# A change to a kernel

A Trainium2 kernel in raw Bass. Each change is traced through the code before it is run; then its result is given, and at the end why.

## The inputs

From the reference program:

~~~python
D_MODEL = 1024
BATCH = 1
SEQ = 256
DEPTH = 2
N_MIXERS = 2
N_CONV_LAYERS = (DEPTH + 1) // 2
N_ATTN_LAYERS = DEPTH // 2
D_FF = 2816
CONV_WIDTH = 31
N_HEADS = 16
HEAD_DIM = D_MODEL // N_HEADS
D_ATTN = N_HEADS * HEAD_DIM
BLOCK_Q = 128
RMS_EPS = 1e-6
LN_EPS = 1e-5
_first_inputs = first_inputs
_narrow_inputs = first_inputs
DEPTH_2 = 1
MLA_HEADS = 8
MLA_NOPE = 128
MLA_ROPE = 64
MLA_V = 128
Q_LORA = 384
KV_LORA = 256
MOBA_HEADS = 8
MOBA_HD = 128
MOBA_BLOCK = 256
MOBA_TOPK = 3
MOBA_QCHUNK = 32
Q_BLOCK = 128
CONV_W = 3
ROPE_THETA = 10000.0
EPS = 1e-6
NEG = -1e30
N_BRANCH = 2
OFF_QLAT = 0
OFF_KVLAT = OFF_QLAT + Q_LORA
OFF_KPE = OFF_KVLAT + KV_LORA
OFF_MOBA = OFF_KPE + MLA_ROPE
OFF_GATE = OFF_MOBA + 3 * MOBA_HEADS * MOBA_HD
IN_COLS = OFF_GATE + N_BRANCH * D_MODEL
F32 = jnp.float32
DEPTH_3 = 1
ATT_HEADS = 8
ATT_HEAD_DIM = 64
ATT_QK_WIDTH = ATT_HEADS * 2 * ATT_HEAD_DIM
ATT_V_WIDTH = ATT_HEADS * 2 * ATT_HEAD_DIM
SSD_EXPAND = 2
SSD_HEAD_DIM = 64
def setup_inputs(seed=0):
    out = dict(first_inputs(seed))
    for name, value in second_inputs(seed + 1).items():
        if name != "x":
            out[name + "_2"] = value
    for name, value in third_inputs(seed + 2).items():
        if name != "x":
            out[name + "_3"] = value
    return out
def setup_inputs(seed=0):
    import zlib
    import numpy as np
    out = dict(_drawn_inputs(seed))
    spreads = {}
    factors = {'attn_norm_2': 8.0,
     'b_gate_2': 8.0,
     'q_norm_2': 8.0,
     'w_uq_2': 8.0,
     'kv_norm_2': 8.0,
     'w_o_mla_2': 2.685,
     'w_o_moba_2': 2.929,
     'ffn_norm_2': 8.0,
     'conv_b_2': 8.0,
     'conv_b_3': 3.359,
     'ssd_norm_w_3': 3.728,
     'lambda_q1_3': 3.079,
     'lambda_k1_3': 3.336,
     'lambda_q2_3': 3.204,
     'lambda_k2_3': 5.418,
     'subln_w_3': 8.0,
     'norm_ffn_w_3': 2.777,
     'b_group_router_3': 5.216,
     'b_expert_router_3': 8.0,
     'final_norm_w_3': 2.75}
    for name, (base, spread) in spreads.items():
        noise = np.random.default_rng([zlib.crc32(name.encode()), seed]).standard_normal(out[name].shape)
        drawn = base * np.exp(spread * noise) if base else spread * noise
        out[name] = jnp.asarray(drawn.astype(out[name].dtype))
    for name, factor in factors.items():
        out[name] = (out[name] * factor).astype(out[name].dtype)
    return out
~~~

## The kernel

This version passes the check below. Parts that the changes do not touch are left out, as marked.

~~~python
from contextlib import ExitStack
import numpy as np
import concourse.bass as bass
from concourse import mybir
P = 128
T = 2
S = T * P
DM = 1024
KC = DM // P
FF = 2816
FC = FF // P
NSLOT = 4
# ... lines 13 to 86 left out
class Chain:
# ... lines 88 to 93 left out
    def __call__(self, ins, done=None):
        sem = done if done is not None else self.sem
        ins.then_inc(sem, 1)
        if self.loop is None:
# ... lines 98 to 124 left out
        self.both = sb("both", [P, 2 * S])
# ... lines 126 to 136 left out
        self.bank = ps("bank", [P, 8, 512])
# ... lines 138 to 402 left out
        for bank, of in ((5, self.fsq(0)), (4, self.sq(0))):
# ... lines 404 to 1045 left out
        for c, taps, bank in ((6, range(self.TAPS), 4), (7, range(self.TAPS), 5),
                              (5, range(self.TAPS - self.SHARED, self.TAPS), 6)):
# ... lines 1048 to 1162 left out
class Heads(Stage):
# ... lines 1164 to 1184 left out
    def project_qk(self, pe, g, bank=0):
# ... lines 1186 to 1207 left out
    def h_waits(self, pe, c):
        norm = self.norm
        if self.h is self.k.hR:
# ... lines 1211 to 1216 left out
    def copy_v(self, out):
        k, nc = self.k, self.k.nc
        if self.h is not k.hR:
# ... lines 1220 to 1469 left out
class Roped(Softmax):
# ... lines 1471 to 1477 left out
    def front(self, pe, g):
        self.project_qk(pe, g, self.qk_bank(g))
        if g == 0 and self.h is self.k.hR:
            self.norm.sum(pe)
        if g == 1 and self.h is self.k.hR:
# ... lines 1483 to 1497 left out
    def take_back(self, act, g, chain):
        if g == 0 and self.h is self.k.hR:
# ... lines 1500 to 1718 left out
        bank = self.qk_bank(g)
# ... lines 1720 to 2104 left out
        chain(nc.scalar.activation(self.scratch(128, 64), self.scratch(64, 64), ACT.Exp, scale=-1.0))
        chain(nc.scalar.activation(self.scratch(128, 64), self.scratch(128, 64), ACT.Ln, bias=1.0), self.log_ready)
# ... lines 2107 to 2451 left out
        both = self.at(self.BOTH, 64)
# ... lines 2453 to 2455 left out
class Route(Stage):
# ... lines 2457 to 2461 left out
    def name_sems(self, sem):
# ... lines 2463 to 2466 left out
        self.row_ready = sem("row_ready")
# ... lines 2468 to 2470 left out
        self.eid_ready = sem("eid_ready")
# ... lines 2472 to 2488 left out
    def pe(self, pe):
# ... lines 2490 to 2498 left out
        nc.tensor.transpose(k.bank[0:1, 4, P:2 * P], k.small[:, 0:1], k.c("ident")).then_inc(self.row_ready, 1)
        pe.wait_ge(self.list_ready, 2)
        nc.tensor.transpose(k.bank[0:1, 4, 2 * P:3 * P], k.small[:, 2:3], k.c("ident")).then_inc(self.row_ready, 1)
# ... lines 2502 to 2507 left out
        last.then_inc(self.row_ready, 1)
    def act(self, act, chain):
# ... lines 2510 to 2514 left out
        act.wait_ge(self.eid_ready, 1)
        act.wait_ge(self.experts.xs_taken, KC)
        self.experts.take_window(act, slice(0, 1)).then_inc(self.experts.xg_ready, 1)
        act.wait_ge(self.row_ready, 3)
        chain(nc.scalar.activation(k.drow[:, :], k.bank[:, 5, :], ACT.Copy), self.rows_taken)
        chain(nc.scalar.activation(k.wrow[:, :], k.bank[:, 6, :], ACT.Copy), self.rows_taken)
    def dve(self, dve, chain):
        k, nc = self.k, self.k.nc
        v = nc.vector
        sm, wk = k.small, k.wk
        def tt(out, a, b, op, done=None):
            chain(v.tensor_tensor(out, a, b, op), done)
        def cols(a, n):
            return sm[:, a:a + n]
        def bc(ap, n):
            return ap.rearrange("p (t n) -> p t n", n=1).to_broadcast([P, T, n])
        def iota(n):
            return k.c("iota")[:, 0:n].rearrange("p (t n) -> p t n", t=1).to_broadcast([P, T, n])
        def first_max(src, n, mx, oh, scr):
            chain(v.tensor_reduce(mx, src, AX, ALU.max))
            tt(scr, src, bc(mx, n), ALU.is_equal)
            chain(v.scalar_tensor_tensor(scr, scr, -256.0, iota(n), ALU.mult, ALU.add))
            chain(v.tensor_reduce(cols(30, 2), scr, AX, ALU.min))
            tt(oh, scr, bc(cols(30, 2), n), ALU.is_equal)
        dve.wait_ge(self.k.w_used, self.used(0))
        logits = wk[:, 0:144].rearrange("p (t n) -> p t n", t=T)
        a = ROW["b_group_router_3"][0]
        assert ROW["b_expert_router_3"][0] == a + 8
        bias = k.row[:, a:a + 72]
        psum = k.bank[:, 5, 0:144].rearrange("p (t n) -> p t n", t=T)
        gl, el = logits[:, :, 0:8], logits[:, :, 8:72]
        for t in range(T):
            chain(v.scalar_tensor_tensor(logits[:, t, :], psum[:, t, :], k.ss[:, 6 + t:7 + t], bias, ALU.mult, ALU.add))
        gsel = wk[:, 160:176].rearrange("p (t n) -> p t n", t=T)
        gscr = wk[:, 176:192].rearrange("p (t n) -> p t n", t=T)
        first_max(gl, 8, cols(4, 2), gsel, gscr)
        ge = wk[:, 300:316].rearrange("p (t n) -> p t n", t=T)
        tt(ge, gl, bc(cols(4, 2), 8), ALU.subtract)
        chain(v.tensor_scalar(gscr, gsel, -1.0, 1e30, ALU.add, ALU.mult))
        for t in range(T):
            e4 = el[:, t, :].rearrange("p (g e) -> p g e", g=8)
            tt(e4, e4, gscr[:, t, :].rearrange("p (g e) -> p g e", e=1).to_broadcast([P, 8, 8]), ALU.add)
        scr = wk[:, 400:528].rearrange("p (t n) -> p t n", t=T)
        first_max(el, 64, cols(6, 2), k.oh[:, 0, :, :], scr)
        chain(v.scalar_tensor_tensor(el, k.oh[:, 0, :, :], -3e30, el, ALU.mult, ALU.add))
        first_max(el, 64, cols(8, 2), k.oh[:, 1, :, :], scr)
        tt(k.oh[:, 2, :, :], k.oh[:, 0, :, :], k.oh[:, 1, :, :], ALU.add, self.oh_ready)
        tt(cols(20, 2), cols(8, 2), cols(6, 2), ALU.subtract, self.exp_in)
        dve.wait_ge(self.rank_ready, 1)
        cnt = k.bank[:, 7, 0:64]
        zero = wk[:, 928:992]
        chain.mark(v.memset(zero, 0.0))
        guess = self.experts.guess
        both, second = guess.at(guess.BOTH, 64), guess.at(guess.SECOND, 64)
        def every(row):
            return row.rearrange("p (t n) -> p t n", t=1).to_broadcast([P, T, NEXP])
        rank = k.bank[:, 6, 0:128].rearrange("p (t n) -> p t n", t=T)
        slots = wk[:, 800:928].rearrange("p (t n) -> p t n", t=T)
        ranks = k.drow[:, 0:128].rearrange("p (t n) -> p t n", t=T)
        tokens, counts = wk[:, 528:592], k.drow[:, 128:192]
        chain.mark(v.tensor_copy(ranks, rank))
        chain(v.tensor_copy(counts, cnt))
        chain(v.tensor_tensor_scan(tokens, counts, zero, 0.0, ALU.add, ALU.add))
        tt(tokens, tokens, counts, ALU.subtract)
        tt(slots, every(tokens), ranks, ALU.add)
        for c in range(2):
            tt(scr, slots, k.oh[:, c, :, :], ALU.mult)
            chain(v.tensor_reduce(k.pslot[:, 2 * c:2 * c + 2], scr, AX, ALU.add))
        self.experts.select(chain)
        of = wk[:, 464:528]
        for n, oh in enumerate((guess.at(guess.FIRST, 64), second)):
            tt(of, tokens, oh, ALU.mult)
            chain(v.tensor_reduce(cols(14 + n, 1), of, AX, ALU.add))
        chain(v.tensor_copy(k.first[0:1, 0:2], cols(14, 2)[0:1, :]), self.eid_ready)
        nb, end, big = wk[:, 600:664], wk[:, 664:728], wk[:, 728:792]
        chain(v.scalar_tensor_tensor(nb, counts, 0.5, guess.at(guess.NEITHER, 64), ALU.is_gt, ALU.mult))
        for n in range(1, S // SLOTS):
            chain(v.scalar_tensor_tensor(nb, counts, n * SLOTS + 0.5, nb, ALU.is_gt, ALU.add))
        chain(v.tensor_tensor_scan(end, nb, zero, 0.0, ALU.add, ALU.add))
        chain(v.tensor_scalar(big, end, k.c("row"), None, ALU.is_le))
        chain(v.tensor_reduce(cols(1, 1), big, AX, ALU.add))
        chain(v.tensor_scalar(cols(0, 1), cols(1, 1), float(NEXP - 1), None, ALU.min), self.list_ready)
# ... lines 2597 to 2604 stand in the diff
        tt(first, big, end, ALU.mult)
        chain(v.tensor_reduce(cols(3, 1), first, AX, ALU.max))
        tt(cols(3, 1), k.c("row"), cols(3, 1), ALU.subtract)
        chain(v.scalar_tensor_tensor(cols(2, 1), cols(3, 1), float(SLOTS), cols(2, 1), ALU.mult, ALU.add))
        tt(nb, end, nb, ALU.subtract)
        chain(v.tensor_scalar(of, nb, k.c("row"), None, ALU.is_le))
        tt(of, of, big, ALU.subtract)
        tt(of, of, both, ALU.mult)
        chain(v.tensor_reduce(cols(3, 1), of, AX, ALU.add))
        chain(v.scalar_tensor_tensor(cols(2, 1), cols(3, 1), float(SLOTS), cols(2, 1), ALU.mult, ALU.add))
        chain(v.tensor_scalar(cols(2, 1), cols(2, 1), float(2 * S), None, ALU.min), self.list_ready)
        base, shift = wk[:, 200:264], wk[:, 320:384]
        tt(base, nb, both, ALU.subtract)
        chain(v.tensor_scalar(base, base, float(SLOTS), 2.0 * SLOTS, ALU.mult, ALU.add))
        tt(shift, base, both, ALU.mult)
        chain(v.scalar_tensor_tensor(shift, second, float(SLOTS), shift, ALU.mult, ALU.subtract))
        tt(slots, every(base), ranks, ALU.add)
        chain(v.scalar_tensor_tensor(scr, ranks, SLOTS - 0.5, every(shift), ALU.is_lt, ALU.mult))
        tt(slots, slots, scr, ALU.add)
        for c in range(2):
            tt(scr, slots, k.oh[:, c, :, :], ALU.mult)
            chain(v.tensor_reduce(k.dest[:, 2 * c:2 * c + 2], scr, AX, ALU.add))
        dve.wait_ge(self.exp_out, 1)
        chain(v.tensor_reduce(cols(10, 2), ge, AX, ALU.add))
        chain(v.tensor_scalar(cols(12, 2), cols(20, 2), 1.0, None, ALU.add))
# ... lines 2630 to 2635 stand in the diff
    PIECES = 3
    fence = False
    def name_sems(self, sem):
        self.sel_ready = sem("sel_ready")
        self.xs_made = sem("xs_made")
        self.xs_taken = sem("xs_taken")
        self.xg_ready = sem("xg_ready")
        self.silu_ready = sem("silu_ready")
        self.hid_ready = sem("hid_ready")
        self.ht_ready = sem("ht_ready")
        self.ht_taken = sem("ht_taken")
        self.y_taken = sem("y_taken")
        self.gw_ready = sem("gw_ready")
        self.put_done = sem("put_done")
        self.tail_chain = sem("tail_chain")
    def rounds(self, eng, less=0):
        return eng.value_load(self.k.rounds[0:1, 2 - less:3 - less], min_val=1, max_val=NBLK // 2)
    WIDE = 2 * S + SLOTS
    XS, XG, Y, SI, HI, HT, GW, TM, G = 1024, 5632, 6144, 6656, 7168, 7424, 7680, 7936, 8192
    GATE, UP, TURN, DOWN = 7, 4, (4, 6), 5
    def __init__(self, k, name, route):
        super().__init__(k, name)
        self.route = route
        self.guess = Guess(k)
        self.half_loaded = k.sem("half_loaded")
    def at_block(self, i, per, h, c):
        per2 = 2 * per
        return per * h + (c - per) if i is None else i * per2 + (per * (h + 1) + c)
    def landing(self, n):
        if n >= NSLOT:
            return (self.half_loaded, 0) if n == NSLOT else (self.k.ext_loaded, 32)
        n = (self.u0 + n) % NSLOT
        return self.k.w_loaded[n], (self.u0 - n + NSLOT - 1) // NSLOT * UNIT_INC
    def arrived(self, eng, i, h, n):
        sem, count = self.landing(self.SLOT[3 * h + n])
        eng.wait_ge(sem, count + 16 * h if i is None else i * 16 + (count + 16 * (h + 1)))
    def freed(self, i, h, n):
        return self.at_block(i, 3, h, self.u0 + NSLOT + n)
    def w(self, base, n):
        return self.k.wk[:, base:base + n]
    SLOT = (1, 2, 3, 5, 4, 0)
    def piece(self, h, n):
        k, n = self.k, self.SLOT[3 * h + n]
        if n == NSLOT:
            return k.big[:, KC:, :].rearrange("p c n -> p (c n)")
        return k.ext[:, :] if n > NSLOT else k.ring[:, (self.u0 + n) % NSLOT, :]
    def sorted_rows(self):
        return self.w(self.XS, KC * self.WIDE).rearrange("p (c n) -> p c n", c=KC)
    def window(self):
        return self.w(self.XG, KC * SLOTS).rearrange("p (c n) -> p c n", c=KC)
    def load(self, sp, e, i, h, guessed=False):
        gate, up = (self.k.arg[name][0][bass.ds(e, 1), :, :].rearrange("e (p a) n -> p (e a n)", p=P)
                    for name in ("w_expert_gate_3", "w_expert_up_3"))
        down = self.k.arg["w_expert_down_3"][0][bass.ds(e, 1), :, :].rearrange("e (m p a) n -> p (e m) (a n)", m=2, p=P)
        for n, w in enumerate((gate, up, down)):
            if not guessed:
                sp.wait_ge(self.k.w_used, self.freed(i, h, n + 1))
            elif self.SLOT[3 * h + n] <= NSLOT:
                sp.wait_ge(self.k.w_used, self.u0 + 1 + self.SLOT[3 * h + n] % NSLOT)
            to = self.piece(h, n)
            sp.dma_start(to if n < 2 else to.rearrange("p (m n) -> p m n", m=2), w).then_inc(self.landing(self.SLOT[3 * h + n])[0], 16)
    def sp(self, sp):
        k = self.k
        sp.wait_ge(self.guess.ready, 1)
        for h in (1, 0):
            self.load(sp, sp.value_load(k.gid[0:1, 1 - h:2 - h], min_val=0, max_val=NEXP - 1), None, h, guessed=True)
        sp.wait_ge(self.route.eid_ready, 2)
        self.load(sp, sp.value_load(k.eid[0:1, 0:1], min_val=0, max_val=NEXP - 1), None, 1)
        with sp.Fori(0, self.rounds(sp, 1)) as i:
            for h in range(2):
                self.load(sp, sp.value_load(k.eid[0:1, bass.ds(i * 2 + (1 + h), 1)], min_val=0, max_val=NEXP - 1), i, h)
    def gather(self, pe):
        k, nc = self.k, self.k.nc
        pe.wait_ge(self.route.norm.xn_ready, 1)
        pe.wait_ge(self.sel_ready, 1)
        for c in range(KC):
            if c >= 3:
                pe.wait_ge(self.xs_taken, c - 2)
            for t in range(T):
                last = nc.tensor.matmul(k.bank[:, 5 + c % 3, :], k.xn[:, t, c * P:(c + 1) * P], self.w(self.G + t * 512, 512),
                                        start=t == 0, stop=t == 1)
            last.then_inc(self.xs_made, 1)
    def take_sorted(self, act):
        k, nc = self.k, self.k.nc
        for c in range(KC):
            act.wait_ge(self.xs_made, c + 1)
            nc.scalar.activation(self.sorted_rows()[:, c, 0:2 * S], k.bank[:, 5 + c % 3, :], ACT.Copy,
                                 scale=k.p("norm_ffn_w_3 by row", c)).then_inc(self.xs_taken, 1)
    def put(self, pe, final=False):
        k, nc = self.k, self.k.nc
        gw, y = self.w(self.GW, S), self.w(self.Y, 512)
        for n in range(4):
            r = slice((n % 2) * SLOTS, (n % 2 + 1) * SLOTS)
            last = nc.tensor.matmul(k.bank[:, n, :], gw[r, (n // 2) * P:(n // 2 + 1) * P], y[r, :], start=False, stop=True,
                                    skip_group_check=True)
            if final:
                last.then_inc(self.put_done, 1)
        if not final:
            last.then_inc(self.put_done, 1)
    def pe(self, pe):
        self.block(pe, None, 1)
        n = self.rounds(pe)
        with pe.Fori(0, n) as i:
            for h in range(2):
                self.block(pe, i, h)
        pe.wait_ge(self.y_taken, n * 2 + 1)
        pe.wait_ge(self.gw_ready, n * 2 + 1)
        self.put(pe, final=True)
    def block(self, pe, i, h):
        k, nc = self.k, self.k.nc
        ident = k.c("ident")
        xg, hid, ht = self.w(self.XG, KC * SLOTS), self.w(self.HI, 256), self.w(self.HT, 256)
        pe.wait_ge(self.xg_ready, self.at_block(i, 1, h, 1))
        for j, bank in enumerate((self.GATE, self.UP)):
            self.arrived(pe, i, h, j)
            if i is None and j == 1:
                pe.wait_ge(self.route.eid_ready, 3)
            for c in range(KC):
                for m in range(2):
                    last = nc.tensor.matmul(k.bank[m * SLOTS:(m + 1) * SLOTS, bank, 0:256], xg[:, c * SLOTS:(c + 1) * SLOTS],
# ... lines 2756 to 2765 stand in the diff
        pe.wait_ge(self.hid_ready, self.at_block(i, 1, h, 1))
        for c in range(4):
            r = slice((c // 2) * SLOTS, (c // 2 + 1) * SLOTS)
            last = nc.tensor.transpose(k.bank[:, self.TURN[c // 2], (c % 2) * SLOTS:(c % 2 + 1) * SLOTS], hid[r, (c % 2) * P:(c % 2 + 1) * P],
                                       ident[r, r])
        last.then_inc(self.ht_ready, 1)
        pe.wait_ge(self.ht_taken, self.at_block(i, 1, h, 1))
        self.arrived(pe, i, h, 2)
        for c in range(4):
            for m in range(2):
                a = c * DM + m * 512
                last = nc.tensor.matmul(k.bank[m * SLOTS:(m + 1) * SLOTS, self.DOWN, :], ht[:, c * SLOTS:(c + 1) * SLOTS],
                                        self.piece(h, 2)[:, a:a + 512], start=c == 0, stop=c == 3)
        last.then_inc(k.w_used, 1)
    def take_window(self, act, index):
        first = act.value_load(self.k.first[0:1, index], min_val=0, max_val=2 * S)
        return self.k.nc.scalar.activation(self.window(), self.sorted_rows()[:, :, bass.ds(first, SLOTS)], ACT.Copy)
    def act(self, act, chain):
        k, nc = self.k, self.k.nc
        def block(i, h):
            act.wait_ge(k.w_used, self.freed(i, h, 1))
            nc.scalar.activation(self.w(self.SI, 256), k.bank[:, self.GATE, 0:256], ACT.Silu).then_inc(self.silu_ready, 1)
            act.wait_ge(k.w_used, self.freed(i, h, 2))
            self.take_window(act, slice(1, 2) if i is None else bass.ds(i * 2 + (h + 2), 1)).then_inc(self.xg_ready, 1)
            act.wait_ge(self.ht_ready, self.at_block(i, 1, h, 1))
            nc.scalar.activation(pair(self.w(self.HT, 256)), k.bank[:, self.TURN[0]:self.TURN[1] + 1:2, 0:P], ACT.Copy).then_inc(self.ht_taken, 1)
            act.wait_ge(k.w_used, self.freed(i, h, 3))
            nc.scalar.activation(self.w(self.Y, 512), k.bank[:, self.DOWN, :], ACT.Copy).then_inc(self.y_taken, 1)
        act.wait_ge(self.route.eid_ready, 3)
        block(None, 1)
        n = self.taken = self.rounds(act)
        with act.Fori(0, n) as i:
            for h in range(2):
                block(i, h)
    def select(self, chain):
        k, v = self.k, self.k.nc.vector
        chain.mark(v.memset(self.sorted_rows()[:, :, 2 * S:], 0.0))
        for t in range(T):
            g = self.w(self.G + t * 512, 512)
            chain(v.tensor_scalar(g, k.c("iota"), k.pslot[:, t:t + 1], None, ALU.is_equal))
            chain(v.scalar_tensor_tensor(g, k.c("iota"), k.pslot[:, 2 + t:3 + t], g, ALU.is_equal, ALU.add),
                  self.sel_ready if t else None)
    def dve(self, dve, chain):
        k, nc = self.k, self.k.nc
        v = nc.vector
        part, gw, tm = k.pslot[:, 4:5], self.w(self.GW, S), self.w(self.TM, S)
        def block(i, h):
            dve.wait_ge(self.silu_ready, self.at_block(i, 1, h, 1))
            dve.wait_ge(k.w_used, self.freed(i, h, 2))
            by_row = self.w(self.HI, 256).rearrange("q (a p) -> q p a", a=2)
            up, gate = (ap.rearrange("q (p a) -> q p a", a=2) for ap in (k.bank[:, self.UP, 0:256], self.w(self.SI, 256)))
            chain(v.tensor_tensor(by_row, up, gate, ALU.mult), self.hid_ready)
            if i is not None:
                dve.wait_ge(self.put_done, self.at_block(i, 1, h, 0))
            chain(v.scalar_tensor_tensor(gw, k.drow[:, 0:S], part, k.wrow[:, 0:S], ALU.is_equal, ALU.mult))
            chain(v.scalar_tensor_tensor(tm, k.drow[:, S:2 * S], part, k.wrow[:, S:2 * S], ALU.is_equal, ALU.mult))
            chain(v.tensor_scalar(part, part, float(SLOTS), None, ALU.add))
            chain(v.tensor_tensor(gw, gw, tm, ALU.add), self.gw_ready)
        chain(v.tensor_copy(part, k.c("slot")))
        dve.wait_ge(self.route.rows_taken, 2)
        block(None, 1)
        n = self.rounds(dve)
        with dve.Fori(0, n) as i:
            chain.enter(i, 6, [(self.hid_ready, 2), (self.gw_ready, 2)])
            for h in range(2):
                block(i, h)
        chain.leave(n)
        chain.sem = self.tail_chain
        self.final.variance(dve, chain, 0)
def first_block(k):
    a, big, plan = k.arg, k.big, []
    def ffn(i, n, g):
        norm = Norm(k, f"n{i}{n}", ("norm_g", g * KC))
        up = norm.up = SevenUp(k, f"up{i}{n}", norm, a["ffn_w_in"][i, n])
        beside = [Angles(k, "ang")] if g == 0 else []
        up.down = SevenDown(k, f"dn{i}{n}", big, a["ffn_w_out"][i, n], 0.5, up)
        return [norm, up] + beside + [up.down]
    for i in range(2):
        plan += ffn(i, 0, 3 * i)
        norm = Norm(k, f"n{i}b", ("norm_g", (3 * i + 1) * KC), scaled=i == 0, column=i == 1)
# ... lines 2846 to 2892 left out
def build(nc, arg, only=None):
    with ExitStack() as ctx:
# ... lines 2895 to 2901 left out
        k.eid, k.rounds, k.first = k.sb("eid", [P, P], I32), k.sb("rounds", [P, 4], I32), k.sb("first", [P, P], I32)
# ... lines 2903 to 2910 left out
        def run(eng, kind, chain=None):
            fences = 0
            for stage in plan:
                f = {"pe": stage.pe, "act": stage.act, "dve": stage.dve, "pool": stage.pool}[kind]
                f(eng, chain) if chain is not None else f(eng)
# ... lines 2916 to 2956 left out
~~~

## The check

Each version is built for the chip and then run in the instruction-level simulator with its race detector on. The run must end, and the outputs must be finite and agree with the reference within bounds. A version can fail by a data race, a semaphore race, a deadlock, NaN or inf, wrong values, a read of memory that it has not written, or a refusal by the build. The simulator fills memory that was never written with NaN and refuses most reads of bytes that still belong to an earlier tile.

## Change 1, to the kernel above

~~~diff
--- before.py
+++ after.py
@@ -2597,8 +2597,6 @@
         chain(v.tensor_copy(k.rounds[0:1, 0:1], end[0:1, NEXP - 1:NEXP]))
         chain(v.tensor_single_scalar(k.rounds[0:1, 1:2], k.rounds[0:1, 0:1], 1, ALU.logical_shift_right))
         chain(v.tensor_single_scalar(k.rounds[0:1, 2:3], k.rounds[0:1, 1:2], 1, ALU.add))
-        dve.wait_ge(self.row_ready, 1)
-        chain(v.tensor_copy(k.eid[0:1, :], k.bank[0:1, 4, P:2 * P]), self.eid_ready)
         first = wk[:, 400:464]
         tt(first, big, counts, ALU.mult)
         chain(v.tensor_reduce(cols(2, 1), first, AX, ALU.add))
@@ -2630,6 +2628,8 @@
         tt(cols(12, 2), cols(12, 2), cols(10, 2), ALU.mult)
         chain(v.reciprocal(k.wgt[:, 0:2], cols(12, 2)))
         tt(k.wgt[:, 2:4], k.wgt[:, 0:2], cols(20, 2), ALU.mult, self.dest_ready)
+        dve.wait_ge(self.row_ready, 2)
+        chain(v.tensor_copy(k.eid[0:1, :], k.bank[0:1, 4, P:2 * P]), self.eid_ready)
         dve.wait_ge(self.row_ready, 2)
         chain(v.tensor_copy(k.first[0:1, 2:P], k.bank[0:1, 4, 2 * P:3 * P - 2]), self.eid_ready)
 class Experts(Stage):
@@ -2756,10 +2756,10 @@
                                             self.piece(h, j)[:, c * 512 + m * 256:c * 512 + (m + 1) * 256],
                                             start=c == 0, stop=c == KC - 1)
             last.then_inc(k.w_used, 1)
-            if i is not None and j == 0:
-                pe.wait_ge(self.y_taken, self.at_block(i, 1, h, 0))
-                pe.wait_ge(self.gw_ready, self.at_block(i, 1, h, 0))
-                self.put(pe)
+        if i is not None:
+            pe.wait_ge(self.y_taken, self.at_block(i, 1, h, 0))
+            pe.wait_ge(self.gw_ready, self.at_block(i, 1, h, 0))
+            self.put(pe)
         if i is None:
             pe.wait_ge(self.route.rows_taken, 2)
         pe.wait_ge(self.sel_ready, 1)
~~~

### Trace

1. The hunks, in order.
 - Hunk 1 removes from `Route.dve` the wait `row_ready` >= 1 and the copy of bank 4 columns 128:256 into `k.eid`, which increments `eid_ready`.
 - Hunk 2 puts that copy after the `dest_ready` product, behind `row_ready` >= 2 and before the copy into `k.first[0:1, 2:P]`.
 - Hunk 3 moves `self.put(pe)` and its waits on `y_taken` and `gw_ready` from between the GATE and UP products to after both. It touches banks 0-3, GW, Y and `put_done`.

2. Values of `eid_ready`. The copy into `k.first[0:1, 0:2]` still gives 1, the moved copy gives 2 and the `first[2:P]` copy gives 3. SP reads `k.eid` and `k.rounds` behind `sp.wait_ge(self.route.eid_ready, 2)`. The `k.rounds` writes still precede the increment to 2 on the vector chain. No printed wait now meets another increment.

3. Can DVE now hang on `row_ready` >= 2? PE needs `list_ready` 1 at most for the first transpose (its wait is among the lines left out), then executes `pe.wait_ge(self.list_ready, 2)`. DVE gives 1 at `cols(0, 1)` and 2 at the `min(..., 2 * S)` line, both ahead of the new wait. Between the two `row_ready` increments PE has only that wait. `exp_out`, awaited before, comes from another engine after `exp_in`, which DVE gave much earlier. No cycle passes through the moved copy.

4. What did the removed wait order besides the copy? PE's first transpose reads `k.small[:, 0:1]`. After `list_ready` 1, DVE writes columns 2, 3, 10:12, 12:14, and no printed line rewrites column 0. The second transpose reads column 2, whose last printed write carries `list_ready` 2. The DVE operations now free of the wait work on SBUF, so none touches bank 4 while PE writes the first transpose there.

5. Is bank 4 intact at the later read? The second transpose writes columns 256:384 and leaves data in 128:256 alone; a transpose clears bits, not those bytes. `row_ready` 2 rides on the second transpose, so both are complete: the Trainium skill's TensorE page says matmuls complete in program order, and an increment on the instruction fires at completion. The next printed writer of bank 4 is UP in the None block, behind `if i is None and j == 1: pe.wait_ge(self.route.eid_ready, 3)`, later than both copies. Lines 2502 to 2507 are left out; `dest_ready` now precedes one more bank 4 read, and whether they write that bank is not shown. The retained `first` copy reads the same bank in the same interval.

6. ACT and `k.first`: `take_window` in Route needs only `eid_ready` 1, whose place is unchanged. Experts' ACT waits for 3. PE reads its rounds after its own wait for 3. DVE reads them after its own chained writes.

7. Counts for `put`. `at_block(i, 1, h, 0)` is 2i+h+1. Trip i=0, h=0 awaits `y_taken` 1 and `gw_ready` 1, both from the None block. Trip i=0, h=1 awaits 2; a middle trip i=2, h=0 awaits 5. The last, i=n-1, h=1, awaits 2n; the closing put awaits 2n+1. These come from the preceding block, so waiting after UP can be met.

8. Does a cycle arise with DVE? In block (0,0) DVE waits for silu and for the UP product, writes HI with `hid_ready`, and only then waits `put_done` >= 1. PE gives UP, then put, then awaits `hid_ready` 2. Put needs `gw_ready` 1, given in the previous DVE block. ACT's silu needs only GATE. Nothing waits in a circle.

9. Can GW or Y be overwritten before put reads them? DVE writes GW after `put_done` >= 2i+h+1; at (0,0) that is 1, the put just moved. ACT writes Y after `freed(i, h, 3)`, which rides on the last DOWN product, later than put on PE. In-order matmul completion orders that.

10. PSUM of the expert block. UP in bank 4 now precedes put. Its former readers are DVE (previous `hid_ready` awaited) and ACT's HT copy (previous `ht_taken` awaited). GATE in bank 7 had its silu read finish before that `hid_ready`. DOWN writes bank 5, whose Y copy must be done; the `y_taken` wait still stands ahead of it. Put works in banks 0-3 while DVE reads 4 and ACT reads 7, so no bank is shared.

11. ACT refills XG after `freed(i, h, 2)`. That used to imply put was finished, but put does not read XG, and both readers of XG precede the increment. SP's refills concern weight pieces, which put does not read either. `last` in the block is still the product that carries each `w_used`.

12. Forecast: no printed ordering is lost. The riskiest access is the later `k.eid` read of bank 4, closed by `row_ready` 2 before it and `eid_ready` 3 before UP; the lines left out keep a small doubt. For put, `put_done` closes GW and the `y_taken` wait closes bank 5. A pass is expected.

Verdict before the run: it passes the check (chance of passing: 91 in 100).

### Result

The version passed the check.

## Why change 1 passed

A near version failed with a data race:

~~~text
PsumBankConflict: PSUM bank conflict (core 0): DVE READ(bank) and the earlier PE WRITE(bank) both use PSUM bank 4, partitions 0-31, and nothing orders them: the earlier instruction is PE instruction #7471 and engine DVE is only synchronized with PE instructions through #7470.
Prior Instruction I-9171 :  PE Matmult wait:S[Route_list_ready]>=2 out=[dt.float32@bank_set+2304:[[4096, 1], [1, 128]]] in=[dt.float32@con_set:[[3459, 128], [1, 128]], dt.float32@small_set+2:[[40, 128], [1, 1]]] start_tensor_calc=True stop_tensor_calc=True is_transpose=True tile_size=(128, 32) tile_position=(0, 0)  update:S[Route_row_ready]++1
[cut]
~~~

From that version to this one:

~~~diff
--- before.py
+++ after.py
@@ -2629,5 +2629,5 @@
         chain(v.reciprocal(k.wgt[:, 0:2], cols(12, 2)))
         tt(k.wgt[:, 2:4], k.wgt[:, 0:2], cols(20, 2), ALU.mult, self.dest_ready)
-        dve.wait_ge(self.row_ready, 1)
+        dve.wait_ge(self.row_ready, 2)
         chain(v.tensor_copy(k.eid[0:1, :], k.bank[0:1, 4, P:2 * P]), self.eid_ready)
         dve.wait_ge(self.row_ready, 2)
~~~

The easiest place to break is the moved copy of `k.bank[0:1, 4, P:2 * P]` into `k.eid`. In its old position it was chained ahead of the DVE operation that gives `list_ready` 2. PE's `pe.wait_ge(self.list_ready, 2)` therefore held the second transpose back until the read was over, and `row_ready` >= 1 was enough.

In its new position `list_ready` 2 has long been given, so that transpose may be writing `k.bank[0:1, 4, 2 * P:3 * P]` while DVE reads. The columns are disjoint, 256:384 against 128:256, but bank and quadrant are the same. The added `dve.wait_ge(self.row_ready, 2)` waits for the increment carried by the second transpose itself.

The near version waited only for 1. Its message names exactly this pair: the DVE read of bank 4 and the PE transpose behind `Route_list_ready` >= 2, with PE ordered only through #7470 and not #7471. The deciding rule is in the message and on the Trainium skill's PSUM page: two engines must be kept apart by bank and quadrant, not by address.

The moved `put` keeps its `y_taken` and `gw_ready` waits. DVE rewrites GW only after `put_done`, and PE writes bank 5 again only after `y_taken`.

The trace in hindsight. The forecast was right. Step 5 decided it: `row_ready` 2 rides on the second transpose, so both PE writes to bank 4 are complete before the read. Step 4 saw that the removed wait mattered only for its copy. Steps 7 to 10 close the move of `put`; their counts recompute: 1, 2, 5 and 2n, then 2n+1 for the closing put. Step 3 rested on left-out lines for the first `list_ready` wait, which it said, and for the source of `exp_out`, which it did not say. Step 5 left open whether lines 2502 to 2507 write bank 4; the pass settles that no unordered access was reported there in the simulator, and nothing about the chip.

To carry over. When a PSUM read is moved past the signal that releases another engine's next write into the same bank, check that its wait covers that later write too, even where the columns are disjoint.
